# A change to a kernel

A Trainium2 kernel in raw Bass. Each change is traced through the code before it is run; then its result is given, and at the end why.

## The inputs

From the reference program:

~~~python
D_MODEL = 1024
BATCH = 1
SEQ = 512
DEPTH = 1
GRID_W = 64
N_MEM = 256
D_HYENA = 512
HYENA_GROUPS = 8
HYENA_ORDER = 2
SHORT_CONV = 3
FILTER_BANDS = 16
FILTER_EMB = 1 + 2 * FILTER_BANDS
FILTER_FF = 64
DECAY_TARGET = 1e-2
FAST_DECAY_PCT = 0.3
SLOW_DECAY_PCT = 1.5
N_Q_HEADS = 8
N_KV_HEADS = 2
HEAD_DIM = 64
D_ATTN = N_Q_HEADS * HEAD_DIM
D_KV = N_KV_HEADS * HEAD_DIM
Q_BLOCK = 128
ROPE_THETA = 10000.0
D_MIX = D_HYENA + D_ATTN
D_IN = (HYENA_ORDER + 1) * D_HYENA + D_ATTN + 2 * D_KV
MEM_HEADS = 4
MEM_HEAD_DIM = 128
D_MEM_ATTN = MEM_HEADS * MEM_HEAD_DIM
N_GROUPS = 4
EXPERTS_PER_GROUP = 4
N_EXPERTS = N_GROUPS * EXPERTS_PER_GROUP
TOP_K = 2
D_EXPERT = 512
EPS = 1e-6
kernel_name = 'hybrid_hyena_gqa_hmoe_encoder'
~~~

The reference program's inputs, by name, type and shape:

~~~text
x: float32 [1, 512, 1024]
mem: float32 [1, 256, 1024]
norm_mix: float32 [1, 1024]
w_in: float32 [1, 1024, 2304]
hyena_short_w: float32 [1, 3, 1536]
hyena_short_b: float32 [1, 1536]
filt_w1: float32 [1, 33, 64]
filt_b1: float32 [1, 64]
filt_w2: float32 [1, 64, 64]
filt_b2: float32 [1, 64]
filt_w3: float32 [1, 64, 2048]
filt_sin_freq: float32 [1, 2, 64]
hyena_skip: float32 [1, 2, 512]
attn_q_norm: float32 [1, 64]
attn_k_norm: float32 [1, 64]
out_norm_hyena: float32 [1, 512]
out_norm_attn: float32 [1, 512]
w_out: float32 [1, 1024, 1024]
norm_xattn: float32 [1, 1024]
norm_mem: float32 [1, 1024]
w_q_mem: float32 [1, 1024, 512]
w_k_mem: float32 [1, 1024, 512]
w_v_mem: float32 [1, 1024, 512]
mem_q_norm: float32 [1, 128]
mem_k_norm: float32 [1, 128]
w_o_mem: float32 [1, 512, 1024]
norm_moe: float32 [1, 1024]
w_router_grp: float32 [1, 1024, 4]
b_router_grp: float32 [1, 4]
w_router_exp: float32 [1, 1024, 16]
b_router_exp: float32 [1, 16]
w_gate: float32 [1, 16, 1024, 512]
w_up: float32 [1, 16, 1024, 512]
w_down: float32 [1, 16, 512, 1024]
~~~

## The kernel

This version passes the check below. Parts that the changes do not touch are left out, as marked.

~~~python
from contextlib import ExitStack
import numpy as np
import concourse.bass as bass
from concourse import mybir
F32 = mybir.dt.float32
F32R = mybir.dt.float32r
I32 = mybir.dt.int32
ALU = mybir.AluOpType
ACT = mybir.ActivationFunctionType
AX = mybir.AxisListType
P = 128
T, D = 512, 1024
TT, KT = T // P, D // P
NM = 256
MT = NM // P
CH = 512
CT = CH // P
HALF = T // 2
NQ, NKV, HD = 8, 2, 64
MH, MHD = 4, 128
NG, EPG = 4, 4
NE = NG * EPG
FE = 512
FB, FF = 33, 64
EPS = 1e-6
# ... lines 26 to 34 stand in the diff
NPR = 4
KB = 1024
COLS = {}
_at = 0
for _name, _n in (("norm_mix", KT), ("norm_xattn", KT), ("norm_mem", KT), ("norm_moe", KT),
                  ("short_w", 3 * 12), ("short_b", 12), ("skip", 2 * CT), ("hyena_norm", CT),
                  ("attn_norm", CT), ("b1", 1), ("b2", 1), ("freq", 2), ("gmq", 1), ("not_first", 1), ("spare", 1), ("token", TT)):
# ... lines 42 to 44 left out
ROWS = {}
_at = 0
for _name, _n in (("gq", HD), ("gk", HD), ("gmq", MHD), ("gmk", MHD), ("b_router", NG + NE),
                  ("first4", 4), ("expert", NE), ("extra", 8)):
# ... lines 49 to 54 stand in the diff
        return [("filt", o, t, way) for t in tiles for way in range(2)]
    def spec(o, f):
        return [("spec", o, f, c) for c in range(4)]
    jobs += [("mk", j) for j in range(MT)] + [("hT", 0, k) for k in range(KT)] + filt(0, range(4))
    jobs += [("mv", j) for j in range(MT)]
    jobs += [("l1", 0)] + spec(0, 0) + filt(1, (0, 1)) + spec(0, 1) + filt(1, (2, 3))
    jobs += [("u", c) for c in range(4)] + [("l1", 1)] + spec(1, 0) + spec(1, 1)
    jobs += [("zT", 0, k) for k in range(4)] + [("u", c) for c in range(4, 8)]
    for o in range(2):
        jobs += ([("zT", o, k) for k in range(4)] if o else []) + [("fwd", o, f, c) for f in range(2) for c in range(4)]
# ... lines 65 to 80 stand in the diff
    jobs += [("mq", i) for i in range(TT)] + [("mqT", h) for h in range(MH)]
    n = TT * 2
    jobs += [("MS", s) for s in range(MAHEAD)]
    for s in range(n):
        if s + MAHEAD < n:
            jobs += [("MS", s + MAHEAD)]
        jobs += [("MPT", s)]
    jobs += [("mo", h) for h in range(MH)]
    jobs += [("wom", h, i) for h in range(2) for i in range(TT)]
    jobs += [("hT", 2, k) for k in range(KT)]
    jobs += [("router",), ("count",), ("records",)]
    return jobs
def build(nc, a, out, xn_dram, y_dram):
    with ExitStack() as ctx:
        base = nc.sbuf_base + (-nc.sbuf_base) % 64
        used = []
        def at(name, kb, shape, dt=F32):
            return nc.alloc_sbuf_tensor_at(name, shape, dt, offset=base + int(kb * KB))
# ... lines 99 to 102 left out
        sum_diff1 = at("sum_diff1", 24, [P, 2, 4, CH])
        qkv = at("qkv", 24, [P, TT, 768])
# ... lines 105 to 117 left out
        zemb = at("zemb", 146, [FB, T])
        a1 = at("a1", 148, [FF, T])
        a2 = at("a2", 150, [FF, T])
        u = at("u", 80, [P, 12, T])
        dft = at("dft", 104, [P, 2, 4, HALF])
        idft = at("idft", 112, [P, 2, 4, HALF])
        spec = at("spec", 120, [P, 2, 2, 4, CH])
        decay = at("decay", 152, [P, 4, CH])
        zt = at("zt", 152, [P, 4, CH])
        q_sq = at("q_sq", 152, [P, TT, 512])
        ep = at("ep", 160, [P, 4, CH])
        mlp_arg = at("mlp_arg", 172, [FF, T])
        mlp_k = at("mlp_k", 174, [FF, T])
        l1sum = at("l1sum", 168, [P, CH])
        rnorm = at("rnorm", 170, [P, CH])
        fabs = [at("fabs0", 172, [P, 2, CH]), at("fabs1", 140, [P, 2, CH])]
        ab = at("ab", 168, [P, 4, CH])
        sum_diff0 = at("sum_diff0", 176, [P, 2, 4, CH])
        sum_diff = [sum_diff0, sum_diff1]
# ... lines 137 to 155 stand in the diff
        mpT = at("mpT", 176, [P, MH, MT, T])
        moT_hi = at("moT_hi", 104, [P, MH, T], F32R)
        moT_lo = at("moT_lo", 112, [P, MH, T], F32R)
        slot = [at(f"slot{s}", 16 * s, [P, 4096]) for s in range(6)]
# ... lines 160 to 186 left out
        blk = at("blk", 202, [P, P])
        tri = at("tri", 202.5, [P, P])
        small = at("small", 203, [P, 400])
        banks = [ctx.enter_context(nc.psum_tensor(f"bank{b}", [P, 512], F32)) for b in range(8)]
        def sem(name):
            return ctx.enter_context(nc.semaphore(name))
        jobs = psum_jobs()
# ... lines 194 to 205 left out
        filled = sem("psum_filled")
        freed = [sem(f"bank{b}_freed") for b in range(8)]
        def bank(job):
            return banks[place[job][0]]
        def wait_filled(eng, job):
            eng.wait_ge(filled, number[job] + 1)
        def free(ins, job):
            ins.then_inc(freed[place[job][0]], 1)
        def wait_freed(eng, job):
            eng.wait_ge(freed[place[job][0]], place[job][1] + 1)
        def open_bank(pe, job):
            b, use = place[job]
            if use:
                pe.wait_ge(freed[b], use)
# ... lines 220 to 239 left out
        s_ab = sem("prod_used")
        s_z = sem("z_ready")
        s_sq = sem("square_done")
        s_rms = sem("rms_ready")
# ... lines 244 to 252 stand in the diff
        s_qsq = sem("q_square_ready")
        s_max = sem("score_max_ready")
        s_exp = sem("exp_done")
        s_att = sem("att_normed")
        s_yh = sem("y_hyena_ready")
# ... lines 258 to 264 stand in the diff
        s_r3 = sem("route_expert_diff")
        s_r4 = sem("route_expert_exp")
        s_oh = sem("onehots_ready")
        s_rec = sem("records_ready")
# ... lines 269 to 288 left out
        def count(b, j):
# ... lines 290 to 292 left out
        def col(name, i=0, n=P):
            c = COLS[name] + i
            return cols[0:n, c:c + 1]
        def row(name):
            lo, hi = ROWS[name]
# ... lines 298 to 316 left out
        for n, piece in enumerate(pieces):
# ... lines 318 to 332 left out
        NSEQ = TT * NQ
# ... lines 334 to 336 left out
        def _(sp_):
# ... lines 338 to 361 left out
            for n in range(NSLOT + 1, len(pieces)):
                load_piece(n)
                if n == last_piece["kv"] + NSLOT:
                    wait_freed(sp_, ("inv", 1, CT - 1))
                    sp_.wait_ge(s_z, 2 * CT)
# ... lines 367 to 373 left out
            wait_freed(sp_, ("mo", MH - 1))
# ... lines 375 to 388 left out
            def expert_load(b, q, c):
                e = sp_.value_load(e_tab[0:1, bass.ds(b, 1)], min_val=0, max_val=NE - 1)
                sp_.wait_ge(s_used, (count(b - 2, 3), count(b - 2, 7), count(b - 1, 11))[c])
# ... lines 392 to 403 left out
            sp_.wait_ge(s_used, count(nb, 3))
# ... lines 405 to 416 left out
        def _(pool):
            steps = [0]
            def link(ins):
                steps[0] += 1
                ins.then_inc(pchain, 1)
                pool.wait_ge(pchain, steps[0])
            def filter_parts(o, t):
# ... lines 424 to 427 left out
                pool.tensor_tensor(sum_diff[o][:, 1, t, :], fwd, bwd, ALU.subtract).then_inc(s_spdm, 1)
            def spec_parts(o, f):
                pool.wait_ge(s_ke, 2 * o + f + 1)
                for c in range(2):
                    pool.tensor_tensor(spec[:, o, f, c, :], ep[:, c, :], ep[:, 2 + c, :], ALU.add)
                    last = pool.tensor_tensor(spec[:, o, f, 2 + c, :], ep[:, c, :], ep[:, 2 + c, :], ALU.subtract)
# ... lines 434 to 442 left out
            for o in range(2):
                for f in range(2):
# ... lines 445 to 447 left out
                    if n:
                        pool.wait_ge(s_ab, n)
# ... lines 450 to 452 left out
                    pool.wait_ge(s_b, n + 1)
                    kre, kim = spec[:, o, f, 2, :], spec[:, o, f, 3, :]
                    pool.tensor_tensor(ep[:, 1, :], ab[:, 2, :], kre, ALU.mult)
# ... lines 456 to 461 stand in the diff
            pool.wait_ge(s_rec, 1)
            pool.wait_ge(s_store, 16 * TT)
            pool.wait_ge(s_tab, 1)
# ... lines 465 to 507 left out
        def _(act):
            steps = [0]
            def link(ins):
                steps[0] += 1
                ins.then_inc(achain, 1)
                act.wait_ge(achain, steps[0])
# ... lines 514 to 517 left out
            eps = small[:, 395:396]
            def rms(src, first, n, count):
                for i in range(n):
                    act.activation(fb_flat, src[:, i, :], ACT.Square, accum_out=small[:, first + i:first + i + 1])\
                        .then_inc(s_sq, 1)
                    act.wait_ge(s_sq, count - n + i + 1)
                act.activation(small[:, 16 + first:16 + first + n], small[:, first:first + n], ACT.Sqrt,
                               bias=eps, scale=1.0 / D).then_inc(s_rms, 1)
            act.wait_ge(ld["cols"], 16)
            link(act.activation(eps, col("token"), ACT.Copy, scale=0.0, bias=EPS))
            def abs_pair(o, t):
                wait_freed(act, ("filt", o, t, 0))
                wait_freed(act, ("filt", o, t, 1))
# ... lines 531 to 539 stand in the diff
                    act.wait_ge(ring_ld[m % NSLOT], 16 * (m // NSLOT + 1))
                    if m >= NSLOT:
                        wait_used(act, m - NSLOT)
                    act.activation(w_hi[m % NSLOT][:], w_raw[m % NSLOT][:], ACT.Copy).then_inc(s_wh, 1)
            def split_hi(job, dst, scale=1.0):
                wait_filled(act, job)
                act.activation(dst, bank(job)[:], ACT.Copy, scale=scale).then_inc(s_hi, 1)
            def centre_tap(lo):
                for c in range(lo, lo + 4):
                    job = ("u", c)
                    wait_filled(act, job)
                    act.activation(u[:, c, :].rearrange("p (two m) -> p two m", two=2),
                                   bank(job)[:].rearrange("p (m two) -> p two m", two=2), ACT.Identity,
                                   bias=col("short_b", c), scale=col("short_w", 12 + c)).then_inc(s_conv, 1)
            def evac(key, n, dst, scale=None):
                for j in range(n):
                    wait_filled(act, (key, j))
                    out_ = dst(j)
                    by = 1.0 if scale is None else small[:, scale + j:scale + j + 1]
                    free(act.activation(out_, bank((key, j))[:, 0:out_.shape[1]], ACT.Copy, scale=by), (key, j))
# ... lines 560 to 568 left out
            def evac_fwd(o):
                for f in range(2):
                    for c in range(4):
                        job = ("fwd", o, f, c)
                        wait_filled(act, job)
                        if c == 0:
                            if o == 0 and f == 0:
                                act.wait_ge(s_kab, 4)
                            else:
                                act.wait_ge(s_ab, 2 * o + f)
# ... lines 579 to 619 left out
            act.activation(row("gq"), row("gq"), ACT.Copy, scale=HD ** -0.5).then_inc(s_gq, 1)
# ... lines 621 to 629 left out
            head_rms(40, MT * MH, MHD, 1)
            weight_hi(23, 3)
            for i in range(TT):
                job = ("q", i)
                wait_filled(act, job)
                if i == 0:
                    wait_filled(act, ("fwd", 1, 1, 3))
                act.activation(q_sq[:, i, :], bank(job)[:], ACT.Square).then_inc(s_qsq, 1)
                free(act.activation(qkv[:, i, 0:512], bank(job)[:], ACT.Copy), job)
# ... lines 639 to 651 stand in the diff
                     ("mkT", j))
# ... lines 653 to 672 stand in the diff
                    wait_filled(act, ("PT", s - NPR))
                c0 = 240 + s
# ... lines 675 to 694 stand in the diff
            def x_norm_squares(first, jobkey, count):
                for i in range(TT):
                    wait_freed(act, (jobkey, 0, i))
                    wait_freed(act, (jobkey, 1, i))
                    act.activation(fb_flat, x2[:, i, :], ACT.Square, accum_out=small[:, first + i:first + i + 1])\
                        .then_inc(s_sq, 1)
                    act.wait_ge(s_sq, count + i + 1)
                    act.activation(small[:, 16 + first + i:17 + first + i], small[:, first + i:first + i + 1], ACT.Sqrt,
                                   bias=eps, scale=1.0 / D).then_inc(s_rms, 1)
            weight_hi(35, 2)
            for k in range(KT):
                split_hi(("hT", 1, k), hT_hi[:, k, :], col("norm_xattn", k))
# ... lines 707 to 711 left out
            for h in range(MH):
                wait_filled(act, ("mqT", h))
                free(act.activation(mqT[:, h, :], bank(("mqT", h))[:], ACT.Copy, scale=col("gmq")), ("mqT", h))
            head_rms(40, TT * MH, MHD, 5)
            act.wait_ge(s_mqn, 1)
            def mem_exp(s):
                i, hp = s // 2, s % 2
                act.wait_ge(s_max, NSEQ + s + 1)
                if s >= NPR:
                    wait_filled(act, ("MPT", s - NPR))
                for c in range(2):
                    ins = act.activation(pr[:, s % NPR, c * NM:(c + 1) * NM], bank(("MS", s))[:, c * NM:(c + 1) * NM], ACT.Exp,
                                         bias=small[:, 180 + 2 * s + c:181 + 2 * s + c],
                                         scale=small[:, 40 + MH * i + 2 * hp + c:41 + MH * i + 2 * hp + c],
# ... lines 726 to 750 left out
            def hi_part(b, slot_, part, j):
                if not isinstance(b, int) or count(b, j) > NHI:
                    act.wait_ge(s_used, count(b, j) - NHI)
                act.activation(e_hi[buffer(b, j)][:], slot[slot_][:, 1024 * part:1024 * (part + 1)], ACT.Copy).then_inc(s_ehi, 1)
            def hi_parts(b, q, lo, hi):
                for j in range(lo, hi):
                    kind, part = j // 4, j % 4
# ... lines 758 to 765 left out
            def silu(b):
                act.wait_ge(s_used, count(b, 3))
# ... lines 768 to 770 left out
            def actT_hi(b):
                act.wait_ge(s_at, b + 1)
                act.activation(gaT_hi[:], banks[4][:], ACT.Copy).then_inc(s_ahi, 1)
            def out_evac(b, q, used):
# ... lines 775 to 777 left out
                act.activation(eo[q][:, 512:D], banks[6][:], ACT.Copy, scale=meta_g[:, q, :]).then_inc(s_oa, 1)
            def turn(b, q):
# ... lines 780 to 787 left out
                first = isinstance(b, int) and b == 0
# ... lines 789 to 809 left out
        def _(dve):
            steps = [0]
            def link(ins):
                steps[0] += 1
                ins.then_inc(dchain, 1)
                dve.wait_ge(dchain, steps[0])
# ... lines 816 to 836 left out
            def split_lo(job, dst, hi, scale):
                dve.wait_ge(s_hi, splits.index(job) + 1)
# ... lines 839 to 842 left out
            for j in range(KT // 2):
                job = ("memT", j)
                dve.wait_ge(s_hi, splits.index(job) + 1)
# ... lines 846 to 857 left out
            dve.reciprocal(small[:, 16:18], small[:, 16:18]).then_inc(s_xn, 1)
# ... lines 859 to 888 left out
            def l1_norm(o):
# ... lines 890 to 894 left out
                dve.reciprocal(rnorm[:], rnorm[:]).then_inc(s_rn, 1)
# ... lines 896 to 945 left out
            def head_sums(x3, sq3, ss):
                link(dve.tensor_tensor(sq3, x3, x3, ALU.mult))
                return dve.tensor_reduce(ss, sq3, AX.X, ALU.add)
# ... lines 949 to 954 left out
            ins.then_inc(s_ms, 1)
            outer_taps(4)
            weight_lo(18, 1)
            def pointwise(o, f):
# ... lines 959 to 963 left out
                if o == 1 and f == 0:
                    wait_filled(dve, ("inv", 0, CT - 1))
                dve.tensor_tensor(ab[:, 2, :], ep[:, 0, :], ep[:, 2, :], ALU.subtract)
                dve.tensor_tensor(ab[:, 3, :], ep[:, 1, :], ep[:, 3, :], ALU.subtract).then_inc(s_b, 1)
# ... lines 968 to 984 left out
                dve.tensor_tensor(s_[:, 3, :], ep[:, 2, :], ab[:, 1, :], ALU.subtract).then_inc(s_ab, 1)
            def gated(o):
                for c in range(CT):
# ... lines 988 to 992 left out
                    dve.tensor_tensor(u[:, c, :], u[:, c, :], u[:, CT * (o + 1) + c, :], ALU.mult).then_inc(s_z, 1)
            def qk(i):
                return qkv[:, i, 0:640].rearrange("p (h d) -> p h d", d=HD)
            def roped(i, keys_done):
# ... lines 997 to 1008 left out
                dve.tensor_tensor(x3, x3, t3, ALU.add).then_inc(s_rope, 1)
                dve.wait_ge(s_rope, i + 1 + keys_done)
# ... lines 1011 to 1026 left out
            for j in range(MT):
                x3 = mk[:, j, :].rearrange("p (h d) -> p h d", d=MHD)
                link(dve.tensor_tensor(x3, x3, small[:, 40 + MH * j:44 + MH * j].unsqueeze(2).to_broadcast([P, MH, MHD]), ALU.mult))
                dve.tensor_tensor(x3, x3, row("gmk").unsqueeze(1).to_broadcast([P, MH, MHD]), ALU.mult).then_inc(s_mkn, 1)
            weight_lo(25, 1)
            dve.wait_ge(s_ms, 1)
            def keys_roped():
# ... lines 1034 to 1040 left out
                link(dve.tensor_tensor(x4, x4, inv.unsqueeze(3).to_broadcast([P, TT, NKV, HD]), ALU.mult))
                link(dve.tensor_tensor(x4, x4, row("gk").unsqueeze(1).unsqueeze(1).to_broadcast([P, TT, NKV, HD]), ALU.mult))
                for w in range(2):
                    for s in range(2):
                        ins = dve.tensor_tensor(t6[:, :, :, s, w, :], x6[:, :, :, s, 1 - w, :],
                                                sn[:, :, s, w, :].unsqueeze(2).to_broadcast([P, TT, NKV, HD // 4]), ALU.mult)
                link(ins)
                link(dve.tensor_tensor(x4, x4, cs.unsqueeze(2).to_broadcast([P, TT, NKV, HD]), ALU.mult))
                dve.tensor_tensor(x4, x4, t4, ALU.add).then_inc(s_rope, 1)
                dve.wait_ge(s_rope, 4)
# ... lines 1051 to 1053 left out
            link(dve.tensor_reduce(small[:, 240:272], q_sq[:].rearrange("p i (h d) -> p (i h) d", d=HD), AX.X, ALU.add))
# ... lines 1055 to 1057 left out
            for i in range(TT):
                wait_freed(dve, ("kv", i))
            keys = qkv[:, :, NQ * HD:(NQ + NKV) * HD].rearrange("p i (h d) -> p i h d", d=HD)
            sq = rope_tmp[:, 0:512].rearrange("p (i h d) -> p i h d", i=TT, d=HD)
            link(dve.tensor_tensor(sq, keys, keys, ALU.mult))
            dve.tensor_reduce(small[:, 230:238], rope_tmp[:, 0:512].rearrange("p (h d) -> p h d", d=HD), AX.X, ALU.add)\
# ... lines 1064 to 1088 stand in the diff
                link(dve.tensor_copy(pairs(yT_hi[:, c, :]), in_time))
                dve.tensor_tensor(pairs(yT_lo[:, c, :]), in_time, pairs(yT_hi[:, c, :].bitcast(F32)), ALU.subtract)\
                    .then_inc(s_yh, 1)
            def gqa_max(s):
                wait_filled(dve, ("S", s))
                c0 = 240 + s
# ... lines 1095 to 1129 stand in the diff
                o3 = att[:, i, :].rearrange("p (h d) -> p h d", d=HD)
                dve.tensor_tensor(o3, o3, small[:, 340 + NQ * i:340 + NQ * (i + 1)].unsqueeze(2).to_broadcast([P, NQ, HD]),
                                  ALU.mult).then_inc(s_att, 1)
            def residual(jobkey, h):
                for i in range(TT):
# ... lines 1135 to 1137 left out
                    free(dve.tensor_tensor(xs, xs, bank(job)[:], ALU.add), job)
            dve.wait_ge(ld["x2"], 16 * TT)
            for k in range(CT):
                split_lo(("yT", k), yT_lo[:, CT + k, :], yT_hi[:, CT + k, :], col("attn_norm", k))
# ... lines 1142 to 1146 left out
            for k in range(KT):
                split_lo(("hT", 1, k), hT_lo[:, k, :], hT_hi[:, k, :], col("norm_xattn", k))
            dve.wait_ge(s_rms, 2 + TT)
            dve.reciprocal(small[:, 24:28], small[:, 24:28]).then_inc(s_xn, 1)
# ... lines 1151 to 1157 left out
            ins.then_inc(s_ms, 1)
# ... lines 1159 to 1200 left out
            dve.reciprocal(small[:, 28:32], small[:, 28:32]).then_inc(s_xn, 1)
# ... lines 1202 to 1216 left out
            dve.tensor_tensor(R3(84, 4), gl, bc(R(80, 4), 4), ALU.subtract).then_inc(s_r1, 1)
# ... lines 1218 to 1238 left out
            dve.tensor_tensor(R(200, 4), R(180, 4), R(176, 4), ALU.subtract).then_inc(s_r3, 1)
# ... lines 1240 to 1259 left out
            for r in range(2):
                at_ = slice(r * TT, (r + 1) * TT)
# ... lines 1262 to 1291 left out
            far, lo, blkn = R(850, 64), R(920, 64), R(990, 64)
# ... lines 1293 to 1317 left out
            dve.tensor_tensor(rec_rhs[:], block_oh.unsqueeze(2).to_broadcast([P, 2 * TT, 3, MAXB]),
                              vals.unsqueeze(3).to_broadcast([P, 2 * TT, 3, MAXB]), ALU.mult).then_inc(s_slot, 1)
# ... lines 1320 to 1336 left out
            dve.tensor_scalar(rec_sb[:, :, 1], rec_sb[:, :, 1], col("spare"), None, ALU.add).then_inc(s_rec, 1)
            def lo_part(b, slot_, part, j):
                dve.wait_ge(s_ehi, count(b, j))
                at_ = slice(1024 * part, 1024 * (part + 1))
# ... lines 1341 to 1346 left out
            def rows_lo(b):
                dve.wait_ge(s_rhi, b + 1)
                for half in range(2):
                    at_ = slice(512 * half, 512 * (half + 1))
                    ins = dve.tensor_tensor(hgT_lo[:, at_], banks[half][:], hgT_hi[:, at_].bitcast(F32), ALU.subtract)
                ins.then_inc(s_rlo, 1)
            def act_mul(b):
                dve.wait_ge(s_silu, b + 1)
                dve.wait_ge(s_used, count(b, 7))
# ... lines 1356 to 1358 left out
            def actT_lo(b):
                dve.wait_ge(s_ahi, b + 1)
                dve.tensor_tensor(gaT_lo[:], banks[4][:], gaT_hi[:].bitcast(F32), ALU.subtract).then_inc(s_alo, 1)
# ... lines 1362 to 1391 left out
        def _(pe):
            def done(ins):
                ins.then_inc(filled, 1)
            def accumulate(job, dst, pairs):
                for n, (l, r) in enumerate(pairs):
                    ins = pe.matmul(dst, l, r, start=(n == 0), stop=(n == len(pairs) - 1))
                return ins
            def transposes(job, srcs, width=P):
                open_bank(pe, job)
                for n, s in enumerate(srcs):
                    ins = pe.transpose(bank(job)[:, n * width:(n + 1) * width], s, ident[:])
                done(ins)
# ... lines 1404 to 1423 left out
            def chunk_jobs(name, act_hi, act_lo, weights_first=False, width=512, part=slice(None), split=None):
                for n in range(first_piece[name], last_piece[name] + 1)[part]:
# ... lines 1426 to 1428 left out
                    for j, job in enumerate(jobs_):
                        if k0 == 0:
                            open_bank(pe, job)
                        tile_ = slice(j * P, (j + 1) * P)
# ... lines 1433 to 1471 left out
            def z_jobs(o):
                for k in range(4):
                    if k == 0:
# ... lines 1475 to 1477 left out
                        else:
                            pe.wait_ge(s_z, CT)
# ... lines 1480 to 1506 left out
            def fwd_jobs(o):
                for f in range(2):
                    for c in range(4):
# ... lines 1510 to 1515 left out
                        done(accumulate(job, bank(job)[:], [(dft[:, k, c, f * P:(f + 1) * P], zt[:, 2 * par + k, :])
                                                            for k in range(2)]))
            def inv_jobs(o):
                pe.wait_ge(s_ab, 2 * o + 2)
                if o == 0:
                    pe.wait_ge(ld["idft"], 16)
                for c in range(CT):
                    job = ("inv", o, c)
                    open_bank(pe, job)
                    for par in range(2):
                        ins = accumulate(job, bank(job)[:, par * HALF:(par + 1) * HALF],
                                         [(sd[:, f, 2 * par + ri, c * P:(c + 1) * P], idft[:, f, 2 * par + ri, :])
                                          for f in range(2) for ri in range(2)])
                    done(ins)
# ... lines 1530 to 1533 left out
            fwd_jobs(1)
            chunk_jobs("q", hT_hi, hT_lo)
            chunk_jobs("kv", hT_hi, hT_lo, width=256)
            inv_jobs(1)
# ... lines 1538 to 1586 stand in the diff
            chunk_jobs("wo0", yT_hi, yT_lo, part=slice(0, 2))
            pe.wait_ge(s_att, TT)
            for k in range(CT):
                transposes(("yT", k), [att[:, i, k * P:(k + 1) * P] for i in range(TT)])
            chunk_jobs("wo0", yT_hi, yT_lo, part=slice(2, None), split=lambda k: ("yT", k - CT))
# ... lines 1592 to 1596 left out
            for h in range(MH):
                transposes(("mqT", h), [mq[:, i, h * MHD:(h + 1) * MHD] for i in range(TT)])
            def mem_score(s):
                i, hp = s // 2, s % 2
                job = ("MS", s)
                open_bank(pe, job)
                if s == 0:
                    for h in range(MH):
                        wait_freed(pe, ("mqT", h))
                    for j in range(2):
                        wait_freed(pe, ("mkT", j))
# ... lines 1608 to 1665 left out
            def gate_up(b, q):
# ... lines 1667 to 1669 left out
                for j in range(8):
                    kind, part = j // 4, j % 4
                    pe.wait_ge(s_elo, count(b, j))
                    for kk in range(2):
                        k = 2 * part + kk
                        tile_, cols_ = slice(k * P, (k + 1) * P), slice(kk * 512, (kk + 1) * 512)
# ... lines 1676 to 1686 left out
            def down(b, q, turn_, j0):
# ... lines 1688 to 1690 left out
                for k in range(4):
                    pe.wait_ge(s_elo, count(turn_, j0 + k))
                    tile_ = slice(k * P, (k + 1) * P)
# ... lines 1694 to 1796 left out
~~~

## The check

Each version is built for the chip and then run in the instruction-level simulator with its race detector on. The run must end, and the outputs must be finite and agree with the reference within bounds. A version can fail by a data race, a semaphore race, a deadlock, NaN or inf, wrong values, a read of memory that it has not written, or a refusal by the build. The simulator fills memory that was never written with NaN and refuses most reads of bytes that still belong to an earlier tile. The race detector takes semaphore waits and drains, with what follows from them, as order. Queue order serves between TensorE's matmuls and transposes, except in the row-tile case below; on another engine it does not order a compute instruction's write after an earlier compute instruction's read, whatever the distance. It also counts as data races, when nothing orders them, two engines on one PSUM bank and 32-partition quadrant, reads included; two matmuls from different row tiles of one tiling mode into one bank and quadrant; and two Pool instructions in which different Q7 cores both read or both write the same 16 partitions, the cores being counted from each operand's start partition. A wait on an engine's compute instruction covers its earlier compute instructions. Most reads of SBUF or PSUM bytes last written under another tensor's name are refused, padding included.

## Change 1, to the kernel above

~~~diff
--- before.py
+++ after.py
@@ -26,9 +26,9 @@
 NB = 28
 MAXB = 24
 SPARE = 2 * T
-AHEAD = 4
+AHEAD = 2
 MAHEAD = 3
-HN_STEP = 6
+HR_STEP = 5
 NHI = 6
 PIECES = 12
 NSLOT = 3
@@ -49,6 +49,7 @@
     ROWS[_name] = (_at, _at + _n)
     _at += _n
 NROWS = _at
+HR_STEPS = [HR_STEP + 3 * c for c in range(CT)]
 def psum_jobs():
     jobs = [("mlp", 0)] + [("memT", j) for j in range(KT // 2)] + [("mlp", 1)]
     def filt(o, tiles):
@@ -65,16 +66,18 @@
         jobs += [("u", c) for c in range(8, 12)] if o == 0 else [(key, i) for key in ("q", "kv") for i in range(TT)]
         jobs += [("inv", o, c) for c in range(CT)]
     jobs += [("mkT", j) for j in range(2)]
-    jobs += [("qT", p) for p in range(NQ // 2)] + [("kT", g) for g in range(NKV)] + [("hn", c) for c in range(CT)]
+    jobs += [("qT", h) for h in range(NQ)] + [("kT", j) for j in range(2 * NKV)] + [("hn",)]
     n = TT * NQ
     jobs += [("S", s) for s in range(AHEAD)]
-    for s in range(-1, n):
+    for s in range(-2, n):
         if s >= 0 and s % NQ == 0:
             jobs += [("O", s // NQ)]
-        if s + 1 + AHEAD < n:
-            jobs += [("S", s + 1 + AHEAD)]
-        if s + 1 < n:
-            jobs += [("PT", s + 1)]
+        if s + 2 + AHEAD < n:
+            jobs += [("S", s + 2 + AHEAD)]
+        if s + 2 < n:
+            jobs += [("PT", s + 2)]
+        if s in HR_STEPS:
+            jobs += [("hr", HR_STEPS.index(s))]
     jobs += [("yT", k) for k in range(CT)]
     jobs += [("wout", h, i) for h in range(2) for i in range(TT)]
     jobs += [("hT", 1, k) for k in range(KT)]
@@ -137,19 +140,27 @@
         sd = at("sd", 176, [P, 2, 4, CH])
         fb = [at("fb0", 192, [P, 2, CH]), at("fb1", 136, [P, 2, CH])]
         tmp = at("tmp", 192, [P, 2, CH])
-        qT = at("qT", 104, [P, NQ // 2, T])
-        kT = at("kT", 112, [P, NKV, T])
-        mkT = at("mkT", 116, [P, MH, NM])
-        kdup = at("kdup", 160, [P, TT, NKV, 2, HD])
+        qs_hi = at("qs_hi", 136, [P, TT, NQ, 2, HD], F32R)
+        qs_lo = at("qs_lo", 136, [P, TT, NQ, 2, HD], F32R)
+        qs = at("qs", 136, [P, TT, NQ, 2, HD])
+        k_split = at("k_split", 160, [P, TT, NKV, 3, HD], F32R)
+        k_parts = at("k_parts", 160, [P, TT, NKV, 3, HD])
+        qT = at("qT", 104, [P, NQ, T], F32R)
+        kT = at("kT", 88, [P, NKV, 2, T], F32R)
+        v_hi = at("v_hi", 192, [P, TT, NKV * HD], F32R)
+        v_lo = at("v_lo", 194, [P, TT, NKV * HD], F32R)
+        mkT = at("mkT", 168, [P, MH, NM])
         x2 = at("x2", 120, [P, TT, D])
         yT_hi = at("yT_hi", 136, [P, KT, T], F32R)
         yT_lo = at("yT_lo", 64, [P, KT, T], F32R)
         att = at("att", 152, [P, TT, 512])
         pr = at("pr", 48, [P, NPR, T])
-        pT = at("pT", 56, [P, NPR, T])
+        pT_hi = at("pT_hi", 56, [P, NPR, T], F32R)
+        pT_lo = at("pT_lo", 72, [P, NPR, T], F32R)
         att_sq = at("att_sq", 172, [P, 512])
+        inv_wide = at("inv_wide", 176, [P, TT, CT, 2, HD])
+        o_sq = at("o_sq", 184, [P, TT, 512])
         y_sq = at("y_sq", 176, [P, CT, CH])
-        y_rs = at("y_rs", 184, [P, CT, CH])
         xn = at("xn", 80, [P, TT, D])
         mq = at("mq", 152, [P, TT, 512])
         mqT = at("mqT", 160, [P, MH, T])
@@ -244,9 +255,16 @@
         s_ms = sem("head_sums_ready")
         s_hrms = sem("head_rms_ready")
         s_abs = sem("filt_abs_ready")
-        s_hroot = sem("hyena_rms_ready")
         s_rope = sem("rope_ready")
-        s_kdup = sem("kdup_ready")
+        s_qhi = sem("q_hi_ready")
+        s_qlo = sem("q_lo_ready")
+        s_khi = sem("k_hi_ready")
+        s_klo = sem("k_lo_ready")
+        s_vhi = sem("v_hi_ready")
+        s_vlo = sem("v_lo_ready")
+        s_phi = sem("probs_hi_ready")
+        s_hrec = sem("hyena_inverse_ready")
+        s_hwide = sem("hyena_inverse_wide")
         s_qinv = sem("qk_norms_ready")
         s_mkn = sem("mk_normed")
         s_ysq = sem("y_square_ready")
@@ -258,7 +276,8 @@
         s_mqn = sem("mq_normed")
         s_mnorm = sem("mem_probs_ready")
         s_gq = sem("gq_scaled")
-        s_asq = sem("att_square_done")
+        s_asq = sem("probs_used")
+        s_osq = sem("out_square_ready")
         s_store = sem("xn_stored")
         s_r1 = sem("route_group_logits")
         s_r2 = sem("route_group_exp")
@@ -456,6 +475,9 @@
                     pool.tensor_tensor(ep[:, 3, :], ab[:, 3, :], kim, ALU.mult)
                     pool.tensor_tensor(tmp[:, 0, :], ab[:, 2, :], kim, ALU.mult)
                     pool.tensor_tensor(tmp[:, 1, :], ab[:, 3, :], kre, ALU.mult).then_inc(s_pb, 1)
+            pool.wait_ge(s_hrec, 1)
+            pool.tensor_copy(inv_wide[:].rearrange("p t c w d -> p (t c w) d"),
+                             small[:, 280:312].unsqueeze(2).to_broadcast([P, 8 * TT, HD])).then_inc(s_hwide, 1)
             for i in range(TT):
                 pool.wait_ge(s_xn, TT + 3 + i + 1)
                 pool.dma_start(xn_dram[i * P:(i + 1) * P, :], xn[:, i, :]).then_inc(s_store, 16)
@@ -531,9 +553,9 @@
                 if 4 * o + t >= 2:
                     act.wait_ge(s_l1, 4 * o + t - 1)
                 act.activation(fabs[t % 2][:], fb[t % 2][:], ACT.Abs).then_inc(s_abs, 1)
-            def head_rms(first, n, width, count):
+            def head_rms(first, n, width, count, floor=None):
                 act.wait_ge(s_ms, count)
-                act.activation(small[:, first:first + n], small[:, first:first + n], ACT.Sqrt, bias=eps,
+                act.activation(small[:, first:first + n], small[:, first:first + n], ACT.Sqrt, bias=eps if floor is None else floor,
                                scale=1.0 / width).then_inc(s_hrms, 1)
             def weight_hi(lo, n):
                 for m in range(lo, lo + n):
@@ -639,13 +661,23 @@
             weight_hi(26, 1)
             evac("kv", TT, lambda i: qkv[:, i, 512:768])
             weight_hi(27, 1)
+            act.wait_ge(s_ab, 4)
+            act.activation(v_hi[:], qkv[:, :, 640:768], ACT.Copy).then_inc(s_vhi, 1)
+            def q_split_hi(i, roped_count):
+                act.wait_ge(s_rope, roped_count)
+                act.activation(qs_hi[:, i, :, 0, :], qkv[:, i, 0:512].rearrange("p (h d) -> p h d", d=HD), ACT.Copy)\
+                    .then_inc(s_qhi, 1)
+            q_split_hi(0, 1)
+            q_split_hi(1, 2)
             head_rms(230, TT * NKV, HD, 2)
+            q_split_hi(2, 3)
             head_rms(240, TT * NQ, HD, 3)
+            act.wait_ge(s_rope, 4)
+            for w in (0, 2):
+                ins = act.activation(k_split[:, :, :, w, :], qkv[:, :, 512:640].rearrange("p i (g d) -> p i g d", d=HD), ACT.Copy)
+            ins.then_inc(s_khi, 1)
+            q_split_hi(3, 5)
             weight_hi(28, 1)
-            act.wait_ge(s_rope, 4)
-            for w in range(2):
-                ins = act.activation(kdup[:, :, :, w, :], qkv[:, :, 512:640].rearrange("p i (g d) -> p i g d", d=HD), ACT.Copy)
-            ins.then_inc(s_kdup, 1)
             for j in range(2):
                 wait_filled(act, ("mkT", j))
                 free(act.activation(mkT[:, 2 * j:2 * j + 2, :].rearrange("p h m -> p (h m)"), bank(("mkT", j))[:], ACT.Copy),
@@ -653,20 +685,15 @@
             for c in range(CT):
                 act.wait_ge(s_z, CT + c + 1)
                 act.activation(y_sq[:, c, :], u[:, c, :], ACT.Square).then_inc(s_ysq, 1)
-            for p in range(NQ // 2):
-                wait_filled(act, ("qT", p))
-                free(act.activation(qT[:, p, :], bank(("qT", p))[:], ACT.Copy), ("qT", p))
-            for g in range(NKV):
-                wait_filled(act, ("kT", g))
-                free(act.activation(kT[:, g, :], bank(("kT", g))[:], ACT.Copy), ("kT", g))
-            for c in range(CT):
-                job = ("hn", c)
-                wait_filled(act, job)
-                free(act.activation(y_rs[:, c, :], bank(job)[:], ACT.Identity, bias=eps, scale=1.0 / HD), job)
-            def hyena_roots():
-                for c in range(CT):
-                    wait_freed(act, ("hn", c))
-                act.activation(y_rs[:], y_rs[:], ACT.Sqrt).then_inc(s_hroot, 1)
+            for h in range(NQ):
+                wait_filled(act, ("qT", h))
+                free(act.activation(qT[:, h, :], bank(("qT", h))[:], ACT.Copy), ("qT", h))
+            for j in range(2 * NKV):
+                wait_filled(act, ("kT", j))
+                free(act.activation(kT[:, j // 2, j % 2, :], bank(("kT", j))[:], ACT.Copy), ("kT", j))
+            job = ("hn",)
+            wait_filled(act, job)
+            free(act.activation(small[:, 280:312], bank(job)[:, 0:32], ACT.Sqrt, bias=eps, scale=1.0 / HD), job)
             def gqa_exp(s):
                 act.wait_ge(s_max, s + 1)
                 if s >= NPR:
@@ -675,20 +702,26 @@
                 free(act.activation(pr[:, s % NPR, :], bank(("S", s))[:], ACT.Exp, bias=small[:, 100 + s:101 + s],
                                     scale=small[:, c0:c0 + 1],
                                     accum_out=small[:, 140 + s:141 + s]), ("S", s))
-            def gqa_pt(s):
+            def gqa_pt_hi(s):
                 wait_filled(act, ("PT", s))
                 if s >= NPR:
                     act.wait_ge(s_asq, s - NPR + 1)
-                free(act.activation(pT[:, s % NPR, :], bank(("PT", s))[:], ACT.Copy), ("PT", s))
+                act.activation(pT_hi[:, s % NPR, :], bank(("PT", s))[:], ACT.Copy).then_inc(s_phi, 1)
+            def out_square(i):
+                job = ("O", i)
+                act.wait_ge(s_asq, (i + 1) * NQ)
+                act.activation(o_sq[:, i, :], bank(job)[:], ACT.Square).then_inc(s_osq, 1)
+                free(act.activation(att[:, i, :], bank(job)[:], ACT.Copy), job)
             for s in range(AHEAD):
                 gqa_exp(s)
             for s in range(NSEQ):
-                gqa_pt(s)
+                gqa_pt_hi(s)
                 if s + AHEAD < NSEQ:
                     gqa_exp(s + AHEAD)
-                if s == HN_STEP + 1:
-                    hyena_roots()
-            head_rms(340, TT * NQ, HD, 4)
+                if s % NQ == 3 and s > NQ:
+                    out_square(s // NQ - 1)
+            out_square(TT - 1)
+            head_rms(340, TT * NQ, HD, 4, floor=0.0)
             for k in range(CT):
                 split_hi(("yT", k), yT_hi[:, CT + k, :], col("attn_norm", k))
             weight_hi(29, 6)
@@ -1064,25 +1097,37 @@
                 .then_inc(s_ms, 1)
             dve.wait_ge(s_ms, 2)
             weight_lo(27, 1)
+            def q_split_lo(i):
+                dve.wait_ge(s_qhi, i + 1)
+                dve.tensor_tensor(qs_lo[:, i, :, 1, :], qkv[:, i, 0:512].rearrange("p (h d) -> p h d", d=HD),
+                                  qs[:, i, :, 0, :], ALU.subtract).then_inc(s_qlo, 1)
             roped(2, 0)
             dve.tensor_copy(small[0:1, 396:397], small[0:1, 240:241]).then_inc(s_ms, 1)
+            q_split_lo(0)
+            q_split_lo(1)
             dve.wait_ge(s_hrms, 2)
             link(dve.reciprocal(small[:, 230:238], small[:, 230:238]))
             keys_roped()
             roped(3, 1)
+            q_split_lo(2)
+            dve.wait_ge(s_khi, 1)
+            dve.tensor_tensor(k_split[:, :, :, 1, :], qkv[:, :, 512:640].rearrange("p i (g d) -> p i g d", d=HD),
+                              k_parts[:, :, :, 0, :], ALU.subtract).then_inc(s_klo, 1)
+            q_split_lo(3)
+            dve.wait_ge(s_vhi, 1)
+            dve.tensor_tensor(v_lo[:], qkv[:, :, 640:768], v_hi[:].bitcast(F32), ALU.subtract).then_inc(s_vlo, 1)
             dve.wait_ge(s_hrms, 3)
             dve.reciprocal(small[:, 240:272], small[:, 240:272]).then_inc(s_qinv, 1)
             gated(1)
             weight_lo(28, 1)
-            def hyena_recip(n):
-                c, piece = n // 4, y_rs[:, n // 4, (n % 4) * P:(n % 4 + 1) * P]
-                if n == 0:
-                    dve.wait_ge(s_hroot, 1)
-                link(dve.reciprocal(piece, piece))
+            def hyena_inverse():
+                wait_freed(dve, ("hn",))
+                dve.reciprocal(small[:, 280:312], small[:, 280:312]).then_inc(s_hrec, 1)
             def hyena_norm(c):
-                src = u[:, c, :].rearrange("p (two m) -> p two m", two=2)
-                rs = y_rs[:, c, :].rearrange("p (two m) -> p two m", two=2)
-                link(dve.scalar_tensor_tensor(src, src, col("hyena_norm", c), rs, ALU.mult, ALU.mult))
+                job = ("hr", c)
+                wait_filled(dve, job)
+                free(dve.scalar_tensor_tensor(u[:, c, :], u[:, c, :], col("hyena_norm", c), bank(job)[:], ALU.mult, ALU.mult), job)
+                wait_freed(dve, job)
                 in_time = u[:, c, :].rearrange("p (two m) -> p m two", two=2)
                 def pairs(ap):
                     return ap.rearrange("p (m two) -> p m two", two=2)
@@ -1095,35 +1140,33 @@
                 top = small[:, 100 + s:101 + s]
                 link(dve.tensor_reduce(top, bank(("S", s))[:], AX.X, ALU.max, negate=True))
                 dve.tensor_tensor(top, top, small[:, c0:c0 + 1], ALU.mult).then_inc(s_max, 1)
-            def att_out(i):
-                job = ("O", i)
-                for h in range(NQ):
-                    wait_freed(dve, ("S", i * NQ + h))
-                link(dve.reciprocal(small[:, 50:58], small[:, 140 + i * NQ:148 + i * NQ]))
-                dve.wait_ge(s_asq, (i + 1) * NQ)
-                o3 = att[:, i, :].rearrange("p (h d) -> p h d", d=HD)
-                free(dve.tensor_tensor(o3, bank(job)[:].rearrange("p (h d) -> p h d", d=HD),
-                                       small[:, 50:58].unsqueeze(2).to_broadcast([P, NQ, HD]), ALU.mult), job)
-                wait_freed(dve, job)
-                ins = head_sums(o3, att_sq[:].rearrange("p (h d) -> p h d", d=HD), small[:, 340 + NQ * i:340 + NQ * (i + 1)])
-                if i < TT - 1:
-                    link(ins)
-                else:
-                    ins.then_inc(s_ms, 1)
+            def gqa_lo(s):
+                job = ("PT", s)
+                dve.wait_ge(s_phi, s + 1)
+                free(dve.tensor_tensor(pT_lo[:, s % NPR, :], bank(job)[:], pT_hi[:, s % NPR, :].bitcast(F32), ALU.subtract), job)
+            def out_sums(i):
+                dve.wait_ge(s_osq, i + 1)
+                return dve.tensor_reduce(small[:, 340 + NQ * i:340 + NQ * (i + 1)], o_sq[:, i, :].rearrange("p (h d) -> p h d", d=HD),
+                                         AX.X, ALU.add)
             dve.wait_ge(s_qinv, 1)
-            for s in range(AHEAD + 1):
+            for s in range(AHEAD):
                 gqa_max(s)
             for s in range(NSEQ):
-                if s + AHEAD + 1 < NSEQ:
-                    gqa_max(s + AHEAD + 1)
-                if s % NQ == 3 and s > NQ:
-                    att_out(s // NQ - 1)
-                n = s - HN_STEP - 3
-                if 0 <= n < 4 * CT:
-                    hyena_recip(n)
-                    if n % 4 == 3:
-                        hyena_norm(n // 4)
-            att_out(TT - 1)
+                if s + AHEAD < NSEQ:
+                    gqa_max(s + AHEAD)
+                gqa_lo(s)
+                if s == 2:
+                    hyena_inverse()
+                if s % NQ == 4 and s > NQ:
+                    link(out_sums(s // NQ - 1))
+                if s - 2 in HR_STEPS:
+                    hyena_norm(HR_STEPS.index(s - 2))
+            for k in range(NSEQ):
+                wait_freed(dve, ("S", k))
+            link(dve.tensor_tensor(small[:, 140:172], small[:, 140:172], small[:, 140:172], ALU.mult))
+            link(out_sums(TT - 1))
+            dve.scalar_tensor_tensor(small[:, 340:372], small[:, 140:172], EPS * HD, small[:, 340:372], ALU.mult, ALU.add)\
+                .then_inc(s_ms, 1)
             dve.wait_ge(s_hrms, 4)
             link(dve.reciprocal(small[:, 340:372], small[:, 340:372]))
             for i in range(TT):
@@ -1538,49 +1581,62 @@
             pe.wait_ge(s_mkn, MT)
             for j in range(2):
                 transposes(("mkT", j), [mk[:, m, h * MHD:(h + 1) * MHD] for h in (2 * j, 2 * j + 1) for m in range(MT)])
-            pe.wait_ge(s_rope, TT + 1)
-            for p in range(NQ // 2):
-                transposes(("qT", p), [qkv[:, i, p * P:(p + 1) * P] for i in range(TT)])
-            pe.wait_ge(s_kdup, 1)
-            for g in range(NKV):
-                transposes(("kT", g), [kdup[:, i, g].rearrange("p w d -> p (w d)") for i in range(TT)])
-            for c in range(CT):
-                job = ("hn", c)
-                open_bank(pe, job)
-                pe.wait_ge(s_ysq, c + 1)
-                done(pe.matmul(bank(job)[:], blk[:], y_sq[:, c, :], start=True, stop=True))
+            pe.wait_ge(s_qlo, TT)
+            for h in range(NQ):
+                transposes(("qT", h), [qs[:, i, h].rearrange("p w d -> p (w d)") for i in range(TT)])
+            pe.wait_ge(s_klo, 1)
+            for j in range(2 * NKV):
+                transposes(("kT", j), [k_parts[:, i, j // 2, j % 2:j % 2 + 2, :].rearrange("p w d -> p (w d)") for i in range(TT)])
+            job = ("hn",)
+            open_bank(pe, job)
+            pe.wait_ge(s_ysq, CT)
+            for t in range(TT):
+                for c in range(CT):
+                    at_ = 2 * (CT * t + c)
+                    ins = pe.matmul(bank(job)[:, at_:at_ + 2], y_sq[:, c, t * P:(t + 1) * P], blk[:, 0::HD], start=True, stop=True)
+            done(ins)
+            def hyena_inverse_T(c):
+                if c == 0:
+                    pe.wait_ge(s_hwide, 1)
+                transposes(("hr", c), [inv_wide[:, t, c].rearrange("p w d -> p (w d)") for t in range(TT)])
             def score(s):
                 i, h = s // NQ, s % NQ
                 job = ("S", s)
                 open_bank(pe, job)
                 if s == 0:
-                    for p in range(NQ // 2):
+                    for p in range(NQ):
                         wait_freed(pe, ("qT", p))
-                    for g in range(NKV):
-                        wait_freed(pe, ("kT", g))
-                lo = HD * (h % 2)
-                done(pe.matmul(bank(job)[:], qT[lo:lo + HD, h // 2, i * P:(i + 1) * P], kT[lo:lo + HD, h // 4, :],
-                               start=True, stop=True))
+                    for j in range(2 * NKV):
+                        wait_freed(pe, ("kT", j))
+                done(accumulate(job, bank(job)[:], [(qT[:, h, i * P:(i + 1) * P], kT[:, h // 4, part, :]) for part in range(2)]))
             def pt(s):
                 wait_freed(pe, ("S", s))
                 transposes(("PT", s), [pr[:, s % NPR, k * P:(k + 1) * P] for k in range(4)])
             def pv(s):
                 i, h = s // NQ, s % NQ
                 job = ("O", i)
+                if s == 0:
+                    pe.wait_ge(s_vlo, 1)
                 if h == 0:
                     open_bank(pe, job)
                 wait_freed(pe, ("PT", s))
-                v0 = 640 + HD * (h // 4)
-                ins = accumulate(job, bank(job)[:, h * HD:(h + 1) * HD],
-                                 [(pT[:, s % NPR, k * P:(k + 1) * P], qkv[:, k, v0:v0 + HD]) for k in range(4)])
+                v0 = HD * (h // 4)
+                pairs = []
+                for k in range(4):
+                    tile_ = slice(k * P, (k + 1) * P)
+                    pairs += [(pT_hi[:, s % NPR, tile_], v_hi[:, k, v0:v0 + HD]), (pT_hi[:, s % NPR, tile_], v_lo[:, k, v0:v0 + HD]),
+                              (pT_lo[:, s % NPR, tile_], v_hi[:, k, v0:v0 + HD])]
+                ins = accumulate(job, bank(job)[:, h * HD:(h + 1) * HD], pairs)
                 ins.then_inc(s_asq, 1)
             for s in range(AHEAD):
                 score(s)
-            for s in range(-1, NSEQ):
-                if s + 1 + AHEAD < NSEQ:
-                    score(s + 1 + AHEAD)
-                if s + 1 < NSEQ:
-                    pt(s + 1)
+            for s in range(-2, NSEQ):
+                if s + 2 + AHEAD < NSEQ:
+                    score(s + 2 + AHEAD)
+                if s + 2 < NSEQ:
+                    pt(s + 2)
+                if s in HR_STEPS:
+                    hyena_inverse_T(HR_STEPS.index(s))
                 if s >= 0:
                     pv(s)
             pe.wait_ge(s_yh, CT)
~~~

### Trace

1. The hunks in order.
   - Constants: `AHEAD` goes from 4 to 2. `HR_STEPS` = 5, 8, 11, 14.
   - `psum_jobs`: 8 `qT`, 4 `kT`, one `hn`, 4 `hr` jobs, and `PT` runs two steps ahead.
   - Buffers: new `qs_hi`, `qs_lo`, `qs`, all at 136 KiB. `k_split` and `k_parts` are both at 160. `kT` goes to 88, `v_hi`/`v_lo` to 192/194, `mkT` to 168, `pT_lo` to 72, `inv_wide` to 176, `o_sq` to 184.
   - Semaphores: split counters, `s_hrec`, `s_hwide`, `s_osq`. `s_hroot` and `s_kdup` go.
   - Pool: one broadcast copy into `inv_wide`.
   - ACT: `v_hi`, `q_split_hi`, `k_split` parts 0 and 2, the `hn` root, `gqa_pt_hi`, `out_square`.
   - DVE: low halves, `hyena_inverse`, `gqa_lo`, `out_sums`.
   - PE: transposes of `qs` and `k_parts`, two-part scores, three-term `pv`, `hr` transposes.

2. Does the new pipeline deadlock? PE issues S0, S1, then S2, PT0, then S3, PT1, then at s=0 S4, PT2, pv(0).
   - `pt(0)` needs exp(0). ACT runs exp(0), exp(1), `gqa_pt_hi(0)`, exp(2). DVE runs max(0), max(1), max(2), `gqa_lo(0)`, and pv(0) follows.
   - At s=16 ACT's `gqa_pt_hi(16)` waits `s_asq` >= 13, which is pv(12). PE issues pv(12) at step 12, before it depends on PT16.
   - At s=31 no score or PT remains, and pv(31) makes `s_asq` 32. `out_square(3)` waits for 32.
   - The printed waits contain no cycle. Bank placement is left out.

3. Does the split prologue stall? `q_split_hi(0, 1)` and `(1, 2)` need `s_rope` 1 and 2. `s_ms` = 2 feeds `head_rms(230...)`. DVE's `roped(2, 0)` makes `s_rope` 3 before `q_split_lo(0)`. `keys_roped` makes 4, and `roped(3, 1)` makes 5. ACT's k split needs 4 and `q_split_hi(3, 5)` needs 5. DVE reaches 5 needing only `s_hrms` 2, which ACT gives before the k split. No stall appears.

4. Are the overlaid regions free?
   - `qs` is 4\*8\*2\*64\*4 = 16 KiB, 136 to 152, over `spec` of order 1 and later under `yT_hi`. ACT's `act.wait_ge(s_ab, 4)` comes after DVE's last use of the Pool products, so `spec` is finished with. `yT_hi` is written only after `hr` is filled, which covers PE's earlier `qT` transposes.
   - `k_split` is 6 KiB over `ep`, and the same `s_ab` wait closes it. It also closes `v_hi`/`v_lo` over `tmp` and `mkT` over `ab`.
   - `kT` covers `u` channels 4 to 7, last read by `gated(0)`. ACT waits `s_z` beyond `CT` first.
   - `inv_wide` covers `y_sq`. Pool waits `s_hrec`, which follows `hn` being freed.
   - `pT_lo` covers the upper half of `yT_lo`, which is written after `s_att`. What stood at 72 earlier is partly in left-out lines.

5. Is ACT's new read of v ordered? `evac("kv", TT, ...)` writes `qkv[:, i, 512:768]` on ACT. After `weight_hi(27, 1)` and `act.wait_ge(s_ab, 4)`, ACT reads `qkv[:, :, 640:768]`. The fourth `s_ab` comes from DVE's pointwise step, which has no printed dependence on the kv evacuation. The old `kdup` read followed `s_rope` 4, which DVE raised after `wait_freed(dve, ("kv", i))`. The removed `hyena_roots` even waited on ACT's own frees. This is a same-engine read after write without a completion wait. The check names write-after-read outside TensorE as unordered, but does not settle this read-after-write case with a large activation between. It remains a possible race.

6. Who writes the bytes that are read as `qs`? ACT writes `qs_hi[:, i, :, 0, :]` with `.then_inc(s_qhi, 1)`. DVE waits `s_qhi` >= i+1, then subtracts `qs[:, i, :, 0, :]`. For i=0 these are the same bytes: 136 KiB plus per-head blocks of 512 bytes, first 256 bytes. The order is sound, but the last write carries the name `qs_hi`, while the read carries `qs`. These are separate `nc.alloc_sbuf_tensor_at` results. No printed line ever writes through `qs`. The check refuses most reads of bytes last written under another tensor's name.

7. Could a view rescue step 6? Other new reads do use one: `v_hi[:].bitcast(F32)` and `pT_hi[:, s % NPR, :].bitcast(F32)` keep the writer's tensor. `qs` does not; `at("qs", 136, ...)` is its own allocation. The same holds for `k_parts`: ACT writes `k_split` parts 0 and 2, DVE writes part 1 under `k_split`, and both DVE's `k_parts[:, :, :, 0, :]` and PE's `k_parts[:, i, j // 2, j % 2:j % 2 + 2, :]` read under a name nobody writes. PE's `qT` transposes read `qs` over `qs_hi` and `qs_lo` bytes too.

8. Are the operands legal and the arithmetic sound? Pool touches only SBUF. DVE's subtraction takes one PSUM input, as the Trainium skill's PSUM page requires. `hn` writes 32 columns, each a matmul of N=2. Transposes fill 512 columns, one bank. The score sums (q_hi+q_lo) with (k_hi, k_lo) then (k_lo, k_hi) across 128 partitions, giving all four products. The deferred normalisation adds EPS\*HD\*sum², which is consistent with dividing by the sum first. These close.

9. Do the new PSUM readers collide? `gqa_pt_hi` reads the PT bank and increments `s_phi`; `gqa_lo` waits `s_phi` before reading and freeing it. `out_square` starts after all eight pv increments and both its reads are on ACT. These close by those waits.

10. Weighing: step 6 applies on every schedule, at the first `q_split_lo(0)`. Step 5 is earlier in the stream but depends on how same-engine read-after-write is judged. The forecast is a refused read of `qs` bytes that belong to `qs_hi`, with a data race on v as the main alternative.

Verdict before the run: it reads memory that it has not written, or goes out of bounds (chance of passing: 30 in 100).

### Result

The version failed with a data race.

~~~text
RaceCondition: Single-core race (core 0)
READ(qkv_59) without proper synchronization with prior op WRITE(qkv_59) which is Activation instruction #113, but this READ is only synchronized with Activation instructions through #103.
Prior Instruction I-1128 : ACT Activation wait:S[psum_filled]>=97 out=[dt.float32@qkv_59_set+512:[[3072, 128], [1, 256]]] in=[dt.float32@bank0_set:[[512, 128], [1, 256]], 0, 1, 0] func=ActivationFunctionType.Copy  update:S[bank0_freed]++1
Current Instruction I-1139 : ACT Activation wait:S[prod_used]>=4 out=[dt.float32r@v_hi_103_set:[[512, 128], [1, 512]]] in=[dt.float32@qkv_59_set+640:[[3072, 128], [768, 4], [1, 128]], 0, 1, 0] func=ActivationFunctionType.Copy  update:S[v_hi_ready]++1
~~~

## Trying a fix

Step 5 found it: #113, I-1128, is a "kv" evacuation writing `qkv` at +512, and I-1139 reads +640 into `v_hi` behind only `prod_used`>=4. ACT must wait for its "kv" frees. Steps 6 and 7's `qs` and `k_parts` names need views too.

~~~diff
--- before.py
+++ after.py
@@ -142,8 +142,8 @@
         tmp = at("tmp", 192, [P, 2, CH])
         qs_hi = at("qs_hi", 136, [P, TT, NQ, 2, HD], F32R)
-        qs_lo = at("qs_lo", 136, [P, TT, NQ, 2, HD], F32R)
-        qs = at("qs", 136, [P, TT, NQ, 2, HD])
+        qs_lo = qs_hi
+        qs = qs_hi[:].bitcast(F32)
         k_split = at("k_split", 160, [P, TT, NKV, 3, HD], F32R)
-        k_parts = at("k_parts", 160, [P, TT, NKV, 3, HD])
+        k_parts = k_split[:].bitcast(F32)
         qT = at("qT", 104, [P, NQ, T], F32R)
         kT = at("kT", 88, [P, NKV, 2, T], F32R)
@@ -663,4 +663,6 @@
             weight_hi(27, 1)
             act.wait_ge(s_ab, 4)
+            for i in range(TT):
+                wait_freed(act, ("kv", i))
             act.activation(v_hi[:], qkv[:, :, 640:768], ACT.Copy).then_inc(s_vhi, 1)
             def q_split_hi(i, roped_count):
~~~

Each "kv" free fires when its evacuation completes, so the four waits order the v read. PE's next opening of such a bank waits for the same free, so no later increment races them, and no cycle arises. The views keep addresses and sizes while reads carry the writer's tensor. The risk is indexing a five-dimensional bitcast view, or a clash with a buffer in left-out lines. A pass is somewhat likelier than not. Chance of passing: 66 in 100.

The patched version passed the check.

The run confirms that the "kv" waits order the `v_hi` read; the patched version was not run on a chip. It cures the fault and takes back no part of the change. The views of `qs` and `k_parts` rode in the same run, so it does not prove that they were needed or enough alone. They give up only the separate names, and the printed lines show no other place to mend.

## Why change 1 failed

The deciding rule is in the message and the check's text: outside TensorE, an engine's read of what it wrote itself needs a wait that covers the write, or a drain. Before the change the printed ACT lines read back only the key columns, 512 to 639, for `kdup`, behind DVE's `s_rope`, and never the v columns, 640 to 767. PE read v behind DVE's waits too; DVE had waited for the "kv" frees.

For a chip the matter is unclear. The Trainium skill's VectorE page measures stale same-engine reads, one with a ScalarE accumulator, and says that one intervening DVE op removes them. Here `weight_hi(27, 1)` puts an ACT activation between.

The trace in hindsight. Step 5 found the pair and the missing wait, but closed as "a possible race", treating a same-engine read after write as undecided. The check's text lists what counts as order: semaphore waits and drains, with queue order serving between TensorE's matmuls and transposes, except in the row-tile case. The removed `hyena_roots` waited on ACT's own frees before it touched `y_rs`, which also pointed to the need.

Step 10 then ranked the alias refusal first, although step 5's read comes earlier on ACT: `v_hi` precedes `q_split_hi(0, 1)`, and `q_split_lo(0)` needs `s_qhi`. Two details elsewhere were also wrong, without effect on the result. Step 3 says that DVE reaches `s_rope` 5 "needing only `s_hrms` 2", but `q_split_lo(0)` and `q_split_lo(1)` come first and wait for `s_qhi` 1 and 2. ACT raises those before `head_rms(230, ...)`, so there is still no stall. Step 8 calls each of the 32 `hn` columns a matmul of N=2, but the loops issue 16 matmuls, each of which writes two columns.

DVE's reads of steps 6 and 7, under `qs` and `k_parts` of bytes written as `qs_hi` and `k_split`, are a refusal by the stated check. No run shows that refusal: the first stopped at the race, and the patched version already had the views.

To carry over. When a change adds a read by an engine other than TensorE of a buffer that the same engine wrote, check that a drain or a wait between them covers the write. The wait may be on the increment of the write itself or of a later compute instruction of that engine. A wait on another engine's semaphore serves only if that engine's increment is itself ordered after the write.
